# Slot budget of the shared 4 KiB working tiles in the convolution, merge and output phase of a hybrid attention layer

A Trainium2 kernel in Tile, reviewed for correctness before it was run.

## The reference

~~~python
import jax, jax.numpy as jnp
from jax import lax
import numpy as np
D_MODEL = 1024
BATCH = 1
SEQ = 1024
DEPTH = 1
GRID_W = 64
CTX_LEN = 256
D_BRANCH = D_MODEL // 2
NA_HEAD_DIM = 64
NA_HEADS = D_BRANCH // NA_HEAD_DIM
WIN_ROWS = 8
WIN_COLS = 16
Q_COLS = 16
BAND_COLS = min(Q_COLS + WIN_COLS, GRID_W)
SHORT_CONV_W = 3
CONF_CONV_W = 31
N_BRANCH = 3
EPS = 1e-6
NEG_INF = -1e30
A_Q = 0 * D_BRANCH
A_K = 1 * D_BRANCH
A_V = 2 * D_BRANCH
A_Z = 3 * D_BRANCH
B_B = 4 * D_BRANCH
B_C = 5 * D_BRANCH
B_V = 6 * D_BRANCH
B_Z = 7 * D_BRANCH
C_GLU = 8 * D_BRANCH
C_Z = 10 * D_BRANCH
GATES = 11 * D_BRANCH
D_IN = GATES + N_BRANCH * D_MODEL
kernel_name = 'hybrid_na_shortconv_conformer_dit'
def rms_norm(x, g):
    x32 = x.astype(jnp.float32)
    y = x32 * lax.rsqrt(jnp.mean(x32 * x32, axis=-1, keepdims=True) + EPS)
    return (y * g.astype(jnp.float32)).astype(x.dtype)
def layer_norm(x, g, b):
    x32 = x.astype(jnp.float32)
    mu = jnp.mean(x32, axis=-1, keepdims=True)
    var = jnp.mean(jnp.square(x32 - mu), axis=-1, keepdims=True)
    y = (x32 - mu) * lax.rsqrt(var + EPS) * g.astype(jnp.float32) + b.astype(jnp.float32)
    return y.astype(x.dtype)
def dw_conv(x, w):
    k = w.shape[0]
    return lax.conv_general_dilated(
        x, w[:, None, :].astype(x.dtype), window_strides=(1,),
        padding=[((k - 1) // 2, k // 2)],
        dimension_numbers=('NWC', 'WIO', 'NWC'),
        feature_group_count=x.shape[-1])
def modulate(x, cond, norm_g, w_ada, b_ada):
    shift, scale, gate = jnp.split(jax.nn.silu(cond) @ w_ada + b_ada, 3, axis=-1)
    if cond.ndim == 2:
        shift, scale, gate = shift[:, None], scale[:, None], gate[:, None]
    return rms_norm(x, norm_g) * (1 + scale) + shift, gate
def heads(t):
    return t.reshape(t.shape[:-1] + (NA_HEADS, NA_HEAD_DIM))
def na_query(z, qn_g):
    return rms_norm(heads(z[..., A_Q:A_K]), qn_g) * NA_HEAD_DIM ** -0.5
def na_kv(zkv, kn_g):
    return rms_norm(heads(zkv[..., :D_BRANCH]), kn_g), heads(zkv[..., D_BRANCH:])
def neighbourhood_attention(q, k, v, kc, vc, rpb):
    bsz, seq, n_h, hd = q.shape
    rows = seq // GRID_W
    win_r = min(WIN_ROWS, rows)
    n_cb = GRID_W // Q_COLS
    qg = q.reshape(bsz, rows, n_cb, Q_COLS, n_h, hd)
    kg = k.reshape(bsz, rows, GRID_W, n_h, hd)
    vg = v.reshape(bsz, rows, GRID_W, n_h, hd)
    qcol = jnp.arange(GRID_W).reshape(n_cb, Q_COLS)
    col_start = jnp.clip(qcol - WIN_COLS // 2, 0, GRID_W - WIN_COLS)
    band_start = jnp.clip(jnp.arange(n_cb) * Q_COLS - WIN_COLS // 2, 0, GRID_W - BAND_COLS)
    band_cols = band_start[:, None] + jnp.arange(BAND_COLS)
    rel = band_cols[:, None, :] - col_start[:, :, None]
    col_valid = (rel >= 0) & (rel < WIN_COLS)
    dcol = jnp.clip(band_cols[:, None, :] - qcol[:, :, None], -(WIN_COLS - 1), WIN_COLS - 1) + WIN_COLS - 1
    n_loc = win_r * BAND_COLS
    def row_block(r):
        rs = jnp.clip(r - win_r // 2, 0, rows - win_r)
        q_r = lax.dynamic_index_in_dim(qg, r, axis=1, keepdims=False)
        k_r = lax.dynamic_slice_in_dim(kg, rs, win_r, axis=1)
        v_r = lax.dynamic_slice_in_dim(vg, rs, win_r, axis=1)
        kb = k_r[:, :, band_cols]
        vb = v_r[:, :, band_cols]
        s_loc = jnp.einsum('bcqhd,brcmhd->bhcqrm', q_r, kb).astype(jnp.float32)
        drow = rs + jnp.arange(win_r) - r + WIN_ROWS - 1
        bias = jnp.transpose(rpb[:, drow][:, :, dcol], (0, 2, 3, 1, 4))
        s_loc = jnp.where(col_valid[:, :, None, :], s_loc + bias.astype(jnp.float32), NEG_INF)
        s_ctx = jnp.einsum('bcqhd,blhd->bhcql', q_r, kc).astype(jnp.float32)
        s = jnp.concatenate([s_loc.reshape(bsz, n_h, n_cb, Q_COLS, n_loc), s_ctx], axis=-1)
        p = jax.nn.softmax(s, axis=-1).astype(v.dtype)
        p_loc = p[..., :n_loc].reshape(bsz, n_h, n_cb, Q_COLS, win_r, BAND_COLS)
        p_ctx = p[..., n_loc:]
        return (jnp.einsum('bhcqrm,brcmhd->bcqhd', p_loc, vb)
                + jnp.einsum('bhcql,blhd->bcqhd', p_ctx, vc))
    out = lax.map(row_block, jnp.arange(rows))
    return jnp.moveaxis(out, 0, 1).reshape(bsz, seq, n_h * hd)
def context_attention(qc, kc, vc):
    s = jnp.einsum('blhd,bmhd->bhlm', qc, kc).astype(jnp.float32)
    p = jax.nn.softmax(s, axis=-1).astype(vc.dtype)
    o = jnp.einsum('bhlm,bmhd->blhd', p, vc)
    return o.reshape(o.shape[:2] + (NA_HEADS * NA_HEAD_DIM,))
def short_conv_branch(z, w_conv):
    bg, cg, val, gz = z[..., B_B:B_C], z[..., B_C:B_V], z[..., B_V:B_Z], z[..., B_Z:C_GLU]
    return bg * dw_conv(cg * val, w_conv) * jax.nn.silu(gz)
def conformer_branch(z, w_conv, b_conv, ln_g, ln_b):
    a, g = z[..., C_GLU:C_GLU + D_BRANCH], z[..., C_GLU + D_BRANCH:C_Z]
    u = dw_conv(a * jax.nn.sigmoid(g), w_conv) + b_conv
    u = jax.nn.silu(layer_norm(u, ln_g, ln_b))
    return u * jax.nn.silu(z[..., C_Z:GATES])
def merge_branches(z, ya, yb, yc, w_out_a, w_out_b, w_out_c, w_o):
    ga, gb, gc = jnp.split(jax.nn.sigmoid(z[..., GATES:]), N_BRANCH, axis=-1)
    m = ga * (ya @ w_out_a) + gb * (yb @ w_out_b) + gc * (yc @ w_out_c)
    return m @ w_o
def hybrid_layer(x, xc, c, c_ctx, lp, update_ctx):
    h, gate = modulate(x, c, lp['norm_g'], lp['w_ada'], lp['b_ada'])
    hc, gate_c = modulate(xc, c_ctx, lp['norm_g'], lp['w_ada'], lp['b_ada'])
    z = h @ lp['w_in']
    if update_ctx:
        zc = hc @ lp['w_in']
        kc, vc = na_kv(zc[..., A_K:A_Z], lp['k_norm_g'])
    else:
        kc, vc = na_kv(hc @ lp['w_in'][:, A_K:A_Z], lp['k_norm_g'])
    q = na_query(z, lp['q_norm_g'])
    k, v = na_kv(z[..., A_K:A_Z], lp['k_norm_g'])
    ya = neighbourhood_attention(q, k, v, kc, vc, lp['rpb']) * jax.nn.silu(z[..., A_Z:B_B])
    yb = short_conv_branch(z, lp['conv_short_w'])
    yc = conformer_branch(z, lp['conv_conf_w'], lp['conv_conf_b'], lp['ln_conf_g'], lp['ln_conf_b'])
    x = x + gate * merge_branches(z, ya, yb, yc, lp['w_out_a'], lp['w_out_b'], lp['w_out_c'], lp['w_o'])
    if update_ctx:
        qc = na_query(zc, lp['q_norm_g'])
        yac = context_attention(qc, kc, vc) * jax.nn.silu(zc[..., A_Z:B_B])
        ybc = short_conv_branch(zc, lp['conv_short_w'])
        ycc = conformer_branch(zc, lp['conv_conf_w'], lp['conv_conf_b'], lp['ln_conf_g'], lp['ln_conf_b'])
        xc = xc + gate_c * merge_branches(zc, yac, ybc, ycc, lp['w_out_a'], lp['w_out_b'], lp['w_out_c'], lp['w_o'])
    return x, xc
def setup_inputs(seed: int = 0) -> dict:
    key = jax.random.key(seed)
    ks = jax.random.split(key, 20)
    def nrm(k, shape, scale):
        return jax.random.normal(k, shape, jnp.float32) * scale
    return {
        'x': nrm(ks[0], (BATCH, SEQ, D_MODEL), 1.0),
        'c': nrm(ks[1], (BATCH, D_MODEL), 1.0),
        'ctx': nrm(ks[2], (BATCH, CTX_LEN, D_MODEL), 1.0),
        'c_ctx': nrm(ks[3], (D_MODEL,), 1.0),
        'norm_g': 1.0 + nrm(ks[4], (DEPTH, D_MODEL), 0.05),
        'w_ada': nrm(ks[5], (DEPTH, D_MODEL, 3 * D_MODEL), D_MODEL ** -0.5),
        'b_ada': nrm(ks[6], (DEPTH, 3 * D_MODEL), 0.02),
        'w_in': nrm(ks[7], (DEPTH, D_MODEL, D_IN), D_MODEL ** -0.5),
        'q_norm_g': 1.0 + nrm(ks[8], (DEPTH, NA_HEAD_DIM), 0.05),
        'k_norm_g': 1.0 + nrm(ks[9], (DEPTH, NA_HEAD_DIM), 0.05),
        'rpb': nrm(ks[10], (DEPTH, NA_HEADS, 2 * WIN_ROWS - 1, 2 * WIN_COLS - 1), 0.1),
        'conv_short_w': nrm(ks[11], (DEPTH, SHORT_CONV_W, D_BRANCH), SHORT_CONV_W ** -0.5),
        'conv_conf_w': nrm(ks[12], (DEPTH, CONF_CONV_W, D_BRANCH), CONF_CONV_W ** -0.5),
        'conv_conf_b': nrm(ks[13], (DEPTH, D_BRANCH), 0.02),
        'ln_conf_g': 1.0 + nrm(ks[14], (DEPTH, D_BRANCH), 0.05),
        'ln_conf_b': nrm(ks[15], (DEPTH, D_BRANCH), 0.02),
        'w_out_a': nrm(ks[16], (DEPTH, D_BRANCH, D_MODEL), D_BRANCH ** -0.5),
        'w_out_b': nrm(ks[17], (DEPTH, D_BRANCH, D_MODEL), D_BRANCH ** -0.5),
        'w_out_c': nrm(ks[18], (DEPTH, D_BRANCH, D_MODEL), D_BRANCH ** -0.5),
        'w_o': nrm(ks[19], (DEPTH, D_MODEL, D_MODEL), D_MODEL ** -0.5),
    }
def reference(x, c, ctx, c_ctx, norm_g, w_ada, b_ada, w_in, q_norm_g, k_norm_g, rpb,
              conv_short_w, conv_conf_w, conv_conf_b, ln_conf_g, ln_conf_b,
              w_out_a, w_out_b, w_out_c, w_o):
    xc = ctx
    for l in range(DEPTH):
        lp = {
            'norm_g': norm_g[l], 'w_ada': w_ada[l], 'b_ada': b_ada[l], 'w_in': w_in[l],
            'q_norm_g': q_norm_g[l], 'k_norm_g': k_norm_g[l], 'rpb': rpb[l],
            'conv_short_w': conv_short_w[l], 'conv_conf_w': conv_conf_w[l],
            'conv_conf_b': conv_conf_b[l], 'ln_conf_g': ln_conf_g[l], 'ln_conf_b': ln_conf_b[l],
            'w_out_a': w_out_a[l], 'w_out_b': w_out_b[l], 'w_out_c': w_out_c[l], 'w_o': w_o[l],
        }
        x, xc = hybrid_layer(x, xc, c, c_ctx, lp, update_ctx=(l < DEPTH - 1))
    return x
_drawn_inputs = setup_inputs
def setup_inputs(seed=0):
    import zlib
    import numpy as np
    out = dict(_drawn_inputs(seed))
    spreads = {}
    factors = {'ctx': 3.369,
     'q_norm_g': 8.0,
     'k_norm_g': 8.0,
     'rpb': 49.503,
     'conv_conf_b': 8.0,
     'ln_conf_g': 7.172,
     'ln_conf_b': 27.228}
    for name, (base, spread) in spreads.items():
        noise = np.random.default_rng([zlib.crc32(name.encode()), seed]).standard_normal(out[name].shape)
        drawn = base * np.exp(spread * noise) if base else spread * noise
        out[name] = __import__('jax').numpy.asarray(drawn.astype(out[name].dtype))
    for name, factor in factors.items():
        out[name] = (out[name] * factor).astype(out[name].dtype)
    return out
~~~

## The kernel before

This version deadlocked:

~~~text
DeadlockException: Deadlock detected!
Tile yal_8556 (needed by I-8559, InstTensorTensor from kernel.py::553) is waiting for a slot of tag 'big' of pool 'bp' (bufs=20); all of that tag's slots are held by cv0_6415, cv1_6898, cv2_7396, cv3_7790, mt_7493, mt_7542, mt_7659, mt_7780, mt_7906, mt_8027, mt_8148, mt_8269, yah_8519, yah_8531, yah_8543, yah_8555, yain_8551, yal_8520, yal_8532, yal_8544.
Tile zps_8923 (needed by I-8924, InstMatmult from kernel.py::82) is waiting for a slot of tag 'x' of pool 'ps_x' (bufs=6); all of that tag's slots are held by ops_8647, ops_8662, ops_8761, ops_8776, ops_8875, ops_8890.
Tile wh_9027 (needed by I-9028, InstTensorCopy from kernel.py::67) is waiting for a slot of tag 'wh' (without tag= or offset=, a tile's tag is its name) of pool 'w' (bufs=9); all of that tag's slots are held by wh_8639, wh_8753, wh_8867, wh_8907, wh_8913, wh_8919, wh_8975, wh_8981, wh_9021.
Tile wr_9093 (needed by I-9094, InstDMACopy from kernel.py::65) is waiting for a slot of tag 'wr' (without tag= or offset=, a tile's tag is its name) of pool 'w' (bufs=3); all of that tag's slots are held by wr_9025, wr_9031, wr_9087.
If the tiles on a line above must be live at the same time, raise bufs= for their tag or give some of them another tag.
  line 806, in kernel: nc = build(ins)
  line 799, in build: with tile.TileContext(nc, schedule_with_timeline_sim=True) as tc:
~~~

Parts that the change does not touch are left out, as marked.

~~~python
from contextlib import ExitStack
import concourse.bass as bass
import concourse.tile as tile
from concourse import mybir
from concourse._compat import with_exitstack
from concourse.masks import make_identity
F32 = mybir.dt.float32
F32R = mybir.dt.float32r
BF16 = mybir.dt.bfloat16
AF = mybir.ActivationFunctionType
ALU = mybir.AluOpType
AX = mybir.AxisListType
PSUM = bass.MemoryType.PSUM
DRAM = bass.MemoryType.DRAM
P = 128
D = 1024
KT = 8
S = 1024
L = 256
EPS = 1e-6
HD = 64
IMG_W = 48
TYPE_OFF = (0, 288, 672)
MASK_N = 960
MASK_PAD = 1024
WARM = 10
NT = 2
ROWS = 14
LAG = 3
EARLY = 6
RAW1 = 6
CTX_AT = (8, 3, 3, 3)
ZB_AHEAD = 3
LO_POOL, LO_POOL2, W_POOL = (7,), (4, 5, 6, 7), (0, 1, 2, 4, 5, 6)
CTX_ROWS = {0: 1, 1: 2, 2: 3, 3: 4, 4: 5, 5: 6, 6: 7, 7: 7}
@with_exitstack
def tile_hybrid(ctx: ExitStack, tc, x, xT, cx, cond, crow, ng, w_ada, b_ada, wqkv, wz,
# ... lines 38 to 40 left out
    cst = ctx.enter_context(tc.tile_pool(name="cst", bufs=1))
    hp_pool = ctx.enter_context(tc.tile_pool(name="hT", bufs=1))
    wp = ctx.enter_context(tc.tile_pool(name="w", bufs=9))
    dram = ctx.enter_context(tc.tile_pool(name="dram", bufs=1, space=DRAM))
    mctx = ExitStack()
    ps_m = mctx.enter_context(tc.tile_pool(name="ps_m", bufs=2, space=PSUM))
    ps_q = mctx.enter_context(tc.tile_pool(name="ps_q", bufs=1, space=PSUM))
    cst.tile([P, 56], F32, name="pad0")
    ident = cst.tile([P, P], F32, name="ident")
    make_identity(nc, ident)
    ones = cst.tile([P, P], F32, name="ones")
    pool.memset(ones, 1.0)
    half_neg = cst.tile([P, 8], F32, name="half_neg")
    pool.memset(half_neg, -0.5)
    def const(src, shape, name):
        t = cst.tile(shape, F32, name=name)
        nc.sync.dma_start(t, src)
        return t
    def rsqrt_mean(dst, ss, n, k):
        pool.tensor_scalar(out=dst, in0=ss, scalar1=1.0 / n, scalar2=EPS, op0=ALU.mult, op1=ALU.add)
        pool.tensor_tensor(out=dst, in0=dst, in1=half_neg[:, :k], op=ALU.pow)
    def split_chunk(src, n, lo_eng, raw=None):
        if raw is None:
            raw = wp.tile([P, 384], F32, tag="wr", name="wr", bufs=3)
            nc.sync.dma_start(raw[:, :n], src)
        hi = wp.tile([P, 384], F32R, tag="wh", name="wh")
        act.copy(hi[:, :n], raw[:, :n])
        lo = wp.tile([P, 384], F32R, tag="wl", name="wl")
        state["lo"] = lo_eng.tensor_tensor(out=lo[:, :n], in0=raw[:, :n], in1=hi[:, :n].bitcast(F32), op=ALU.subtract)
        return hi, lo
    def load_w(src, kts, lo_eng):
        parts = []
        for k0 in range(0, kts, 3):
            n = min(3, kts - k0)
            hi, lo = split_chunk(src[:, k0 * P : (k0 + n) * P], n * P, lo_eng)
            for i in range(n):
                parts.append((hi[:, i * P : (i + 1) * P], lo[:, i * P : (i + 1) * P]))
        return parts
    def mm3(ps, terms):
        n = len(terms)
# ... lines 81 to 84 left out
    def qkv_weights(hp):
        return [split_chunk(wqkv[hp, :, k * 384 : (k + 1) * 384], 384, (dve, pool)[k % 2]) for k in range(KT)]
    vd = [dram.tile([S, P], F32, name=f"vd{i}") for i in range(4)]
    yad = [dram.tile([P, S], F32, name=f"yad{i}") for i in range(4)]
    ud = [dram.tile([P, S], F32, name=f"ud{i}") for i in range(4)]
    zad = [dram.tile([P, S], F32, name=f"zad{i}") for i in range(4)]
    zbd = [dram.tile([P, S], F32, name=f"zbd{i}") for i in range(ZB_AHEAD)]
    ZA, BG, CG, BV, BZ, CA, CGL, CZ, GT = 0, 4, 8, 12, 16, 20, 24, 28, 32
    B512 = [slice(0, 512), slice(512, 1024)]
    state = {}
    qg8 = cst.tile([P, 1], F32, name="qg8")
    kgn = cst.tile([P, 1], F32, name="kgn")
    def qkv(hp, w=None, cts=None, first=(), psc=None, mid=None):
        w = w or qkv_weights(hp)
        qT = a1.tile([P, S], F32, tag="qT", name="qT")
        kT = a1.tile([P, 8, P], F32, tag="kT", name="kT")
        kcT = a1.tile([P, L], F32, tag="kcT", name="kcT")
        tms = []
        def image(ts):
            for t in ts:
# ... lines 105 to 107 left out
                else:
                    ps = ps_m.tile([P, 512], F32, tag="m", name="ps")
                    mm3(ps[:, :384], [(hcols(0, k, sl), hcols(1, k, sl), w[k][0], w[k][1]) for k in range(KT)])
                tm = a1.tile([P, 256], F32, tag="tm", name="tm", bufs=5)
                raw = a1.tile([P, 384], F32, tag="raw", name="raw", bufs=3)
# ... lines 113 to 116 left out
                if t % 4 == 3:
                    hf = t // 4
                    ps = ps_q.tile([P, 512], F32, tag="q", name="psq")
# ... lines 120 to 123 left out
                    ps = ps_q.tile([P, 512], F32, tag="q", name="psk")
# ... lines 125 to 129 left out
        def values():
            vb = a1.tile([P, 8, P], F32, tag="vb", name="vb")
            vsrc = vd[hp].rearrange("(r j c) d -> j r c d", r=16, j=8, c=8)
            for j in range(8):
                nc.sync.dma_start(vb[:, j, :], vsrc[j])
            return vb
        def context():
            vc = [a1.tile([P, 2, P], F32R, tag=f"vc{h}", name="vc") for h in range(2)]
            pc = psc or [ps_m.tile([P, 512], F32, tag="m", name="psc"), ps_q.tile([P, 512], F32, tag="q", name="psc")]
            for k in range(KT):
                if cts:
                    cht = cts[k // 2][:, k % 2]
                else:
                    cht = a1.tile([P, 2 * L], F32R, tag="cht", name="cht", bufs=4)
# ... lines 144 to 151 left out
            pst_ = ps_q.tile([P, 512], F32, tag="q", name="pskc")
            for t in range(2):
                tm = a1.tile([P, 256], F32, tag="tm", name="tmc", bufs=5)
                raw = a1.tile([P, 384], F32, tag="raw", name="rawc", bufs=3)
# ... lines 156 to 164 left out
            act.activation(kcT, pst_[:, :L], AF.Identity, scale=kgn)
            return vc
        if mid:
            image(range(8))
# ... lines 169 to 176 left out
    def norm(ps, dst, n):
        sq = a1.tile([P, 256], F32, tag="sqh", name="sqh", bufs=1)
        act.activation(sq[:, : n * HD], ps, AF.Square)
        ss = cst.tile([P, 4], F32, tag="ssh", name="ssh", bufs=3)
# ... lines 181 to 184 left out
    hlf = [[hp_pool.tile([P, 2, 512], F32R, name=f"ha{k}") for k in range(KT)]]
    def hcols(part, k, sl):
        o = sl.start // 512
        return hlf[o][k][:, part, sl.start - o * 512 : sl.stop - o * 512]
    rp = ctx.enter_context(tc.tile_pool(name="rp", bufs=6, side="right"))
    chd = dram.tile([KT, P, 2 * L], F32, name="chd")
    def tmp(name="tmp"):
        return rp.tile([P, 512], F32, tag="tmp", name=name)
    a1ctx = ExitStack()
    a1 = a1ctx.enter_context(tc.tile_pool(name="a1", bufs=1))
    A_t = cst.tile([P, KT, 2], F32, name="A_t")
    B_t = cst.tile([P, KT, 2], F32, name="B_t")
# ... lines 197 to 199 left out
    def glu_steps(i, load=None):
# ... lines 201 to 203 left out
        for b in range(2):
            ps = ps_m.tile([P, 512], F32, tag="m", name="gps")
# ... lines 206 to 211 left out
        for b in range(2):
            ps = ps_m.tile([P, 512], F32, tag="m", name="aps")
# ... lines 214 to 216 left out
    with tc.tile_pool(name="st", bufs=1) as st, tc.tile_pool(name="ps_t", bufs=1, space=PSUM) as pst:
        zr = rp.tile([P, 512], F32R, tag="tmp", name="zr")
        dve.tensor_copy(zr, half_neg[:, 0:1].broadcast_to([P, 512]))
        warm = pst.tile([P, 512], F32, tag="t", name="warm", bufs=NT)
        for i in range(WARM):
            pe.matmul(warm, zr[:, :P], zr, start=True, stop=True)
        def row4k(name, dt=F32):
            return st.tile([P, D], dt, tag="row", name=name, bufs=ROWS)
        def four(t):
            return t.rearrange("p (a b n) -> p a b n", a=2, b=2)
        def two(t):
            return t.rearrange("p (a n) -> p a n", a=2)
        cond_t = const(cond, [P, KT, 2], "cond_t")
        sig = cst.tile([P, KT, 2], F32, name="sig")
        act.activation(sig, cond_t, AF.Sigmoid)
        dve.tensor_tensor(out=cond_t, in0=cond_t, in1=sig, op=ALU.mult)
        def silu_rows(i):
            r = row4k("sc1") if i else st.tile([P, D], F32, name="sc")
            for h in range(2):
                ps = pst.tile([P, 512], F32, tag="t", name="c_ps", bufs=NT)
# ... lines 237 to 240 left out
                else:
                    dve.tensor_copy(r[:, B512[h]], ps)
            return four(r)
        def load_w_ada(k):
            ws = []
            for j in (1, 0):
                w = four(hp_pool.tile([P, D], F32, tag=f"hb{7 - 2 * k - j}", name="wada") if 2 * k + j < EARLY else row4k("wada"))
                nc.sync.dma_start(w, four(w_ada[j, k]))
                ws.append(w)
            return ws
        def load_x(src, t, x_):
            nc.sync.dma_start(x_, four(src[t * P : (t + 1) * P, :]))
            return x_
        def normed(xt, eng=dve):
            sq = st.tile([P, 2, 2, 256], BF16, tag="sq", name="sq")
            ss = st.tile([P, 1], F32, tag="ss", name="ss", bufs=2)
            act.activation(sq, xt, AF.Square, accum_out=ss)
            rs = st.tile([P, 1], F32, tag="rs", name="rs", bufs=2)
            rsqrt_mean(rs, ss, D, 1)
            eng.tensor_scalar(out=xt, in0=xt, scalar1=rs, scalar2=None, op0=ALU.mult)
            return xt
        def modulated(k, tiles, i, hi, lo, on=act, sub=dve):
            n = len(tiles) * P
            pt = pst.tile([P, 512], F32, tag="t", name="xT_ps", bufs=NT)
# ... lines 265 to 268 left out
            xh = st.tile([P, 512], F32, tag="xh", name="xh", bufs=3)
# ... lines 270 to 277 left out
        b1 = cst.tile([P, KT], F32, name="b1")
        pool.tensor_scalar(out=b1, in0=b_t[:, 8:16], scalar1=1.0, scalar2=None, op0=ALU.add)
        x0 = [load_x(x, t, four(a1.tile([P, D], F32, tag=("qT", "kT", "vb")[t], name="xt")) if t < 3 else four(row4k("xt"))) for t in range(4)]
        wa = [load_w_ada(0)]
        scx = silu_rows(1)
        first = [ps_m.tile([P, 512], F32, tag="m", name="ps") for t in range(2)]
        first += [pst.tile([P, 512], F32, tag="k", name="ps", bufs=3) for t in range(3)]
        first.append(ps_q.tile([P, 512], F32, tag="q", name="ps"))
        dx = st.tile([P, KT, 2], F32, name="dx")
        w0 = []
        def image_ada(k):
            junk = st.tile([P, 2, 2, 256], BF16, tag="junk", name="junk", bufs=1)
            da = st.tile([P, 2], F32, tag="da", name="da", bufs=2)
# ... lines 291 to 295 left out
        def ctx_ada(i):
            k, j = i // 2, i % 2
            w, d = wa[k][j], dx[:, k, j : j + 1]
            if i not in CTX_ROWS:
                junk = st.tile([P, 2, 2, 256], BF16, tag="junk", name="junk", bufs=1)
                dve.scalar_tensor_tensor(out=junk, in0=w, scalar=1.0, in1=scx, op0=ALU.mult, op1=ALU.mult, accum_out=d)
            else:
                pool.tensor_tensor(out=w, in0=w, in1=scx, op=ALU.mult)
                sq = st.tile([P, 2, 2, 256], BF16, tag="sq", name="sq")
# ... lines 305 to 316 left out
        def second(k):
            hlf[1].append(hp_pool.tile([P, 2, 512], F32R, tag=f"hb{k}", name=f"hb{k}"))
# ... lines 319 to 354 left out
        pool.tensor_tensor(out=A_t[:, :, 1], in0=dx[:, :, 0], in1=b1, op=ALU.add)
        pool.tensor_tensor(out=A_t[:, :, 1], in0=A_t[:, :, 1], in1=ng_t, op=ALU.mult)
        pool.tensor_tensor(out=B_t[:, :, 1], in0=dx[:, :, 1], in1=b_t[:, :8], op=ALU.add)
        ch0 = []
        def load_rows(src):
            hi, lo = row4k("ghi", F32R), row4k("glo", F32R)
            for o in range(0, D, 384):
                sl = slice(o, min(o + 384, D))
                raw = wp.tile([P, 384], F32, tag="wr", name="wr", bufs=3)
                n = sl.stop - o
                nc.sync.dma_start(raw[:, :n], src[:, sl])
                act.copy(hi[:, sl], raw[:, :n])
                dve.tensor_tensor(out=lo[:, sl], in0=raw[:, :n], in1=hi[:, sl].bitcast(F32), op=ALU.subtract)
            return [(hi[:, k * P : k * P + P], lo[:, k * P : k * P + P]) for k in range(KT)]
        def context_h():
            for k in range(0, KT, 2):
                c = two(row4k("ch0", F32R))
                for i in range(2):
                    modulated(k + i, xc, 1, c[:, i, :L], c[:, i, L:], dve, pool)
                nc.sync.dma_start(chd[k : k + 2].rearrange("k p n -> p k n"), c.bitcast(F32))
                ch0.append(c)
        def middle():
            g = glu_steps(0, load_rows)
            for c in (0, 1, 0):
                context_h() if c else next(g, None)
        w1raw = []
        for k in range(0, RAW1, 2):
            r = row4k("w1raw")
            nc.sync.dma_start(r[:, :768], wqkv[1, :, k * 384 : k * 384 + 768])
            w1raw += [r[:, :384], r[:, 384:768]]
        qkv(0, w0, ch0, first, [pst.tile([P, 512], F32, tag="k", name="psc", bufs=3) for _ in range(2)], middle)
        w1 = [split_chunk(wqkv[1, :, k * 384 : k * 384 + 384], 384, (dve, pool)[k % 2], w1raw[k] if k < RAW1 else None)
              for k in range(KT)]
    with tc.tile_pool(name="at", bufs=1, reuse_waits="tile") as at, \
            tc.tile_pool(name="ps_s", bufs=1, space=PSUM) as ps_s, \
            tc.tile_pool(name="ps_p", bufs=2, space=PSUM) as ps_p:
        mk = []
        mka = at.tile([P, 2, MASK_PAD], BF16, name="mka")
        for hf in range(2):
            m = mka[:, hf]
            for i in range(3):
                o, n = TYPE_OFF[i], (288, 384, 288)[i]
                mt_ = tmp("mt_")
                nc.sync.dma_start(mt_[:, :n], mask[hf, :, o : o + n])
                act.copy(m[:, o : o + n], mt_[:, :n])
            mk.append(m)
        qlz = []
        for h in range(2):
            t = at.tile([P, S], F32R, name=f"qlz{h}")
            pool.memset(t[HD - h * HD : P - h * HD].bitcast(F32), 0.0)
            qlz.append(t)
        pbuf = []
        for i in range(4):
            t = at.tile([P, 768], F32, name=f"pbuf{i}")
            pad = t[:, :512].rearrange("p (j m) -> p j m", j=4)
            pool.memset(pad[:, :, 96:] if i % 2 == 0 else pad[:, :, :32], 0.0)
            pbuf.append(t)
        def stacks(hp, h):
            qT, kT, kcT, vb, vc = state[hp]
            hs = slice(h * HD, h * HD + HD)
            os = slice(HD - h * HD, P - h * HD)
            qd = at.tile([P, S], F32R, tag=f"qd{h}", name="qd")
            ql = qlz[h]
            ks = at.tile([P, 8, P], F32R, tag=f"ks{h}", name="ks")
            kc = at.tile([P, L], F32R, tag=f"kc{h}", name="kc")
            vs = at.tile([P, 8, P], F32R, tag=f"vs{h}", name="vs")
            dve.tensor_copy(qd[hs], qT[hs])
            dve.tensor_copy(qd[os], qT[hs])
            dve.tensor_tensor(out=ql[hs], in0=qT[hs], in1=qd[hs].bitcast(F32), op=ALU.subtract)
            act.copy(kc[hs], kcT[hs])
            dve.tensor_tensor(out=kc[os], in0=kcT[hs], in1=kc[hs].bitcast(F32), op=ALU.subtract)
            act.copy(ks[hs], kT[hs])
            dve.tensor_tensor(out=ks[os], in0=kT[hs], in1=ks[hs].bitcast(F32), op=ALU.subtract)
            act.copy(vs[:, :, hs], vb[:, :, hs])
            pool.tensor_tensor(out=vs[:, :, os], in0=vb[:, :, hs], in1=vs[:, :, hs].bitcast(F32), op=ALU.subtract)
            return qd, ql, ks, kc, vs, vc[h]
        def attend(hp):
            ya = at.tile([P, 16, 64], F32, tag="ya", name="ya", bufs=1)
            for h in range(2):
                head = 2 * hp + h
                qd, ql, ks, kc, vs, vc = stacks(hp, h)
                hs = slice(h * HD, h * HD + HD)
                os = slice(HD - h * HD, P - h * HD)
                vt = []
                for hf in range(2):
                    v = at.tile([P, 12, IMG_W], F32, tag="vimg", name="vimg", bufs=2)
                    nc.sync.dma_start(v, rpbs[head, :, 4 - 4 * hf : 16 - 4 * hf])
                    vt.append(v)
                for cb in range(4):
                    j0, j1 = max(0, 2 * cb - 1), min(8, 2 * cb + 3)
                    n = j1 - j0
                    ty = (0, 1, 1, 2)[cb]
                    jj = j0 - (2 * cb - 1)
                    pts = []
                    for hf in range(2):
                        bias = at.tile([P, 384], F32, tag="bias", name="bias", bufs=3)
                        bv = bias[:, : n * 96].rearrange("p (j r c) -> p j r c", j=n, r=12)
                        iv = vt[hf][:, :, jj * 8 : (jj + n) * 8].rearrange("p r (j c) -> p j r c", j=n)
                        mv = mk[hf][:, TYPE_OFF[ty] : TYPE_OFF[ty] + n * 96].rearrange("p (j r c) -> p j r c", j=n, r=12)
                        pool.tensor_tensor(out=bv, in0=mv, in1=iv, op=ALU.subtract)
                        sl = ps_s.tile([P, 512], F32, tag="sl", name="sl")
                        sc = ps_s.tile([P, 512], F32, tag="sc", name="sc")
                        qs = slice(hf * 512 + cb * P, hf * 512 + cb * P + P)
                        rs = slice(hf * 32, hf * 32 + 96)
                        slv = sl[:, : n * 96].rearrange("p (j m) -> p j m", j=n)
                        pe.matmul(sc[:, :L], qd[:, qs], kc, start=True, stop=False)
                        pe.matmul(sc[:, :L], ql[:, qs], kc, start=False, stop=True)
                        pe.matmul(slv, qd[:, qs], ks[:, j0:j1, rs], start=True, stop=False)
                        pe.matmul(slv, ql[:, qs], ks[:, j0:j1, rs], start=False, stop=True)
                        mn = cst.tile([P, 4], F32, tag="mn", name="mn", bufs=4)
                        dve.tensor_reduce(out=mn[:, 0:1], in_=sc[:, :L], axis=AX.X, op=ALU.min)
                        pt = pbuf[(cb % 2) * 2 + hf]
                        pl = pt[:, :512].rearrange("p (j m) -> p j m", j=4)[:, :n, rs]
                        dve.tensor_tensor_reduce(pl, slv, bias[:, : n * 96].rearrange("p (j m) -> p j m", j=n),
                                                 1.0, mn[:, 0:1], ALU.add, ALU.min, mn[:, 1:2])
                        act.activation(pt[:, 512:768], sc[:, :L], AF.Exp, bias=mn[:, 1:2], scale=-1.0, accum_out=mn[:, 2:3])
                        act.activation(pl, pl, AF.Exp, bias=mn[:, 1:2], scale=-1.0, accum_out=mn[:, 3:4])
                        dve.tensor_tensor(out=mn[:, 0:1], in0=mn[:, 2:3], in1=mn[:, 3:4], op=ALU.add)
                        dve.reciprocal(out=mn[:, 0:1], in_=mn[:, 0:1])
                        dve.tensor_scalar(out=pl, in0=pl, scalar1=mn[:, 0:1], scalar2=None, op0=ALU.mult)
                        dve.tensor_scalar(out=pt[:, 512:768], in0=pt[:, 512:768], scalar1=mn[:, 0:1], scalar2=None, op0=ALU.mult)
                        pts.append(pt)
                    chunks = [(c * P, vs[:, j0 + c, :]) for c in range(n)] + [(512 + t * P, vc[:, t, :]) for t in range(2)]
                    py = ps_s.tile([P, 512], F32, tag="py", name="py")
                    for g in range(0, n + 2, 2):
                        m = min(2, n + 2 - g)
                        pp = ps_p.tile([P, 512], F32, tag="pp", name="pp")
                        for c in range(m):
                            o = chunks[g + c][0]
                            for hf in range(2):
                                pe.transpose(out=pp[:, c * 256 + hf * P : c * 256 + hf * P + P],
                                             in_=pts[hf][:, o : o + P], identity=ident)
                        ph = at.tile([P, 512], F32R, tag="ph", name="ph", bufs=3)
                        act.copy(ph[:, : m * 256], pp[:, : m * 256])
                        plo = at.tile([P, 512], F32R, tag="plo", name="plo", bufs=3)
                        dve.tensor_tensor(out=plo[:, : m * 256], in0=pp[:, : m * 256], in1=ph[:, : m * 256].bitcast(F32), op=ALU.subtract)
                        for c in range(m):
                            a = chunks[g + c][1]
                            cs_ = slice(c * 256, c * 256 + 256)
                            pe.matmul(py[:, :256], a, ph[:, cs_], start=g + c == 0, stop=False)
                            pe.matmul(py[:, :256], a, plo[:, cs_], start=False, stop=g + c == n + 1)
                    yl = at.tile([P, 256], F32, tag="yl", name="yl", bufs=2)
                    act.copy(yl[hs], py[os, :256])
                    dve.tensor_tensor(out=ya[hs, :, cb * 16 : cb * 16 + 16],
                                      in0=py[hs, :256].rearrange("p (r c) -> p r c", c=16),
                                      in1=yl[hs].rearrange("p (r c) -> p r c", c=16), op=ALU.add)
            nc.sync.dma_start(yad[hp], ya.rearrange("p r c -> p (r c)"))
        def silu_out(ct, dst):
            w = load_w(wz[ct], KT, pool)
            for b in range(2):
                ps = ps_m.tile([P, 512], F32, tag="m", name="zaps")
                mm3(ps, [(w[k][0], w[k][1], hcols(0, k, B512[b]), hcols(1, k, B512[b])) for k in range(KT)])
                t = tmp("flt")
                act.activation(t, ps, AF.Sigmoid)
                dve.tensor_tensor(out=t, in0=ps, in1=t, op=ALU.mult)
                nc.sync.dma_start(dst[:, B512[b]], t)
        for hp in range(4):
            attend(hp)
            if hp < 3:
                qkv(hp + 1, w1 if hp == 0 else None)
            if hp < 3:
                glu(hp + 1)
        for i in range(4):
            silu_out(ZA + i, zad[i])
        for i in range(ZB_AHEAD):
            silu_out(BZ + i, zbd[i])
        ahead = {}
        for dm in range(2):
            w = load_w(wz[GT + KT + dm], KT, pool)
            ahead[1, dm] = []
            for b in range(2):
                ps = ps_m.tile([P, 512], F32, tag="m", name="gps")
                mm3(ps, [(w[k][0], w[k][1], hcols(0, k, B512[b]), hcols(1, k, B512[b])) for k in range(KT)])
                t = tmp("gsig")
                act.activation(t, ps, AF.Sigmoid)
                ahead[1, dm].append(t)
    mctx.close()
    a1ctx.close()
    bp = ctx.enter_context(tc.tile_pool(name="bp", bufs=1, reuse_waits="tile"))
    ps_x = ctx.enter_context(tc.tile_pool(name="ps_x", bufs=6, space=PSUM, reuse_waits="tile"))
    ps_l = ctx.enter_context(tc.tile_pool(name="ps_l", bufs=2, space=PSUM, reuse_waits="tile"))
    cnt = [0]
    def zproj(ct):
        w = load_w(wz[ct], KT, pool if ct % 2 else dve)
        banks = []
        for b in range(2):
            ps = ps_x.tile([P, 512], F32, tag="x", name="zps")
            sl = slice(b * 512, b * 512 + 512)
            mm3(ps, [(w[k][0], w[k][1], hcols(0, k, sl), hcols(1, k, sl)) for k in range(KT)])
            banks.append(ps)
        return banks
    def silu(ps):
        t = tmp("sg")
        act.activation(t, ps, AF.Sigmoid)
        dve.tensor_tensor(out=t, in0=ps, in1=t, op=ALU.mult)
        return t
    def split(hi, lo, src, eng):
        act.copy(hi, src)
        eng.tensor_tensor(out=lo, in0=src, in1=hi.bitcast(F32), op=ALU.subtract)
    def big(name, n=S, dt=F32):
        return bp.tile([P, n], dt, tag="big", name=name, bufs=20)
    def ytile(name):
        return big(name, dt=F32R)
    cf_t = const(cf, [P, 4, 31], "cf_t")
    cfb_t = const(cfb, [P, 4], "cfb_t")
    lng_t = const(lng, [P, 4], "lng_t")
    lnb_t = const(lnb, [P, 4], "lnb_t")
    cs_t = const(cs, [P, 4, 3], "cs_t")
    cst.tile([P, 16], F32, name="pad1")
    onesr = cst.tile([P, P], F32R, name="onesr")
    cst.tile([P, 112], F32, name="pad2")
    act.copy(onesr, ones)
    cv = []
    def conv_steps():
        for i in range(4):
            u = bp.tile([P, 1152], F32, tag="u", name="upad", bufs=4)
            pool.memset(u[:, 0:15], 0.0)
            pool.memset(u[:, 1039:1056], 0.0)
            nc.sync.dma_start(u[:, 15:1039], ud[i])
            y = big(f"cv{i}")
            cv.append(y)
            dve.tensor_scalar(out=y, in0=u[:, 0:S], scalar1=cf_t[:, i, 0:1], scalar2=cfb_t[:, i : i + 1], op0=ALU.mult, op1=ALU.add)
            yield
            for j in range(1, 31):
                dve.scalar_tensor_tensor(out=y, in0=u[:, j : j + S], scalar=cf_t[:, i, j : j + 1], in1=y, op0=ALU.mult, op1=ALU.add)
                yield
    conv = conv_steps()
    def conv_step(n):
        for _ in range(n):
            next(conv, None)
    gate = cst.tile([P, KT], F32, name="gate")
    cr = big("cr")
    nc.sync.dma_start(cr, crow[0:1, :].broadcast_to([P, D]))
    crs = big("crs")
    act.activation(crs, cr, AF.Sigmoid)
    pool.tensor_tensor(out=crs, in0=crs, in1=cr, op=ALU.mult)
    for k in range(KT):
        gw = big("gw")
        nc.sync.dma_start(gw, w_ada[2, k])
        dve.tensor_tensor_reduce(gw, gw, crs, 1.0, 0.0, ALU.mult, ALU.add, gate[:, k : k + 1])
    dve.tensor_tensor(out=gate, in0=gate, in1=b_t[:, 16:24], op=ALU.add)
    mt = [None] * KT
    mfin = []
    def merge(br, ys):
        for dm in range(KT):
            gs = ahead.get((br, dm))
            if gs is None:
                g = zproj(GT + br * KT + dm)
            w = load_w(wout[br, dm], 4, dve if dm % 2 else pool)
            if br == 1:
                mt[dm] = big("mt")
                conv_step(8)
            if gs is None:
                gs = []
                for b in range(2):
                    t = tmp("gsig")
                    act.activation(t, g[b], AF.Sigmoid)
                    gs.append(t)
            for b in range(2):
                sl = B512[b]
                ps = ps_x.tile([P, 512], F32, tag="x", name="ops")
                mm3(ps, [(w[k][0], w[k][1], ys[k][0][:, sl], ys[k][1][:, sl]) for k in range(4)])
                if br == 1:
                    dve.tensor_tensor(out=mt[dm][:, sl], in0=ps, in1=gs[b], op=ALU.mult)
                else:
                    dve.tensor_tensor(out=gs[b], in0=ps, in1=gs[b], op=ALU.mult)
                    (pool if br == 0 else dve).tensor_tensor(out=mt[dm][:, sl], in0=mt[dm][:, sl], in1=gs[b], op=ALU.add)
            if br == 2:
                mh = big("mh", dt=F32R)
                ml = big("ml", dt=F32R)
                for b in range(2):
                    split(mh[:, B512[b]], ml[:, B512[b]], mt[dm][:, B512[b]], dve)
                mfin.append((mh, ml))
    yb_s = []
    for i in range(4):
        u = bp.tile([P, 1152], F32, tag="u", name="bu", bufs=4)
        pool.memset(u[:, 0:1], 0.0)
        pool.memset(u[:, 1025:1026], 0.0)
        conv_step(4)
        c = zproj(CG + i)
        cc = []
        for b in range(2):
            t = tmp("cg")
            act.copy(t, c[b])
            cc.append(t)
        conv_step(4)
        v = zproj(BV + i)
        for b in range(2):
            dve.tensor_tensor(out=u[:, 1 + b * 512 : 513 + b * 512], in0=v[b], in1=cc[b], op=ALU.mult)
        y = big("by")
        dve.tensor_scalar(out=y, in0=u[:, 0:S], scalar1=cs_t[:, i, 0:1], scalar2=None, op0=ALU.mult)
        for j in (1, 2):
            dve.scalar_tensor_tensor(out=y, in0=u[:, j : j + S], scalar=cs_t[:, i, j : j + 1], in1=y, op0=ALU.mult, op1=ALU.add)
        conv_step(4)
        g = zproj(BG + i)
        for b in range(2):
            dve.tensor_tensor(out=y[:, B512[b]], in0=g[b], in1=y[:, B512[b]], op=ALU.mult)
        conv_step(4)
        if i >= ZB_AHEAD:
            z = zproj(BZ + i)
        yh, yl_ = ytile("ybh"), ytile("ybl")
        for b in range(2):
            if i < ZB_AHEAD:
                t = tmp("zb")
                nc.sync.dma_start(t, zbd[i][:, B512[b]])
            else:
                t = silu(z[b])
            pool.tensor_tensor(out=t, in0=t, in1=y[:, B512[b]], op=ALU.mult)
            split(yh[:, B512[b]], yl_[:, B512[b]], t, dve)
        yb_s.append((yh, yl_))
    merge(1, yb_s)
    conv_step(200)
    def ltmp(name):
        return bp.tile([P, 512], F32, tag="ltmp", name=name, bufs=2)
    def col_sums(src_fn):
        res = []
        for b in range(2):
            ps = ps_l.tile([P, 512], F32, tag="l", name="sums")
            for i in range(4):
                s = src_fn(i, b)
                hi = bp.tile([P, 512], F32R, tag="lnh", name="lnh", bufs=2)
                lo = bp.tile([P, 512], F32R, tag="lnl", name="lnl", bufs=2)
                split(hi, lo, s, dve)
                pe.matmul(ps, onesr, hi, start=i == 0, stop=False)
                pe.matmul(ps, onesr, lo, start=False, stop=i == 3)
            res.append(ps)
        return res
    sums = col_sums(lambda i, b: cv[i][:, B512[b]])
    for b in range(2):
        for i in range(4):
            dve.scalar_tensor_tensor(out=cv[i][:, B512[b]], in0=sums[b], scalar=-1.0 / 512, in1=cv[i][:, B512[b]], op0=ALU.mult, op1=ALU.add)
    def square(i, b):
        t = ltmp("sq")
        act.activation(t, cv[i][:, B512[b]], AF.Square)
        return t
    sums = col_sums(square)
    var = cst.tile([P, KT], F32, name="var")
    for b in range(2):
        for t in range(4):
            j = ltmp("junk")
            dve.tensor_tensor_reduce(j[:, :P], sums[b][:, t * P : (t + 1) * P], ident, 1.0, 0.0, ALU.mult, ALU.add,
                                     var[:, b * 4 + t : b * 4 + t + 1])
    rsqrt_mean(var, var, 512, KT)
    for b in range(2):
        ps = ps_l.tile([P, 512], F32, tag="l", name="rstd")
        for t in range(4):
            j = ltmp("diag")
            dve.tensor_scalar(out=j[:, :P], in0=ident, scalar1=var[:, b * 4 + t : b * 4 + t + 1], scalar2=None, op0=ALU.mult)
            pe.matmul(ps[:, t * P : (t + 1) * P], ones, j[:, :P], start=True, stop=True)
        for i in range(4):
            c = cv[i][:, B512[b]]
            dve.tensor_tensor(out=c, in0=ps, in1=c, op=ALU.mult)
            dve.tensor_scalar(out=c, in0=c, scalar1=lng_t[:, i : i + 1], scalar2=lnb_t[:, i : i + 1], op0=ALU.mult, op1=ALU.add)
            t = ltmp("lsg")
            act.activation(t, c, AF.Sigmoid)
            pool.tensor_tensor(out=c, in0=c, in1=t, op=ALU.mult)
    ya_s = []
    for i in range(4):
        ya, za_ = big("yain"), big("zain")
        nc.sync.dma_start(ya, yad[i])
        nc.sync.dma_start(za_, zad[i])
        yh, yl_ = ytile("yah"), ytile("yal")
        for b in range(2):
            pool.tensor_tensor(out=ya[:, B512[b]], in0=za_[:, B512[b]], in1=ya[:, B512[b]], op=ALU.mult)
            split(yh[:, B512[b]], yl_[:, B512[b]], ya[:, B512[b]], dve)
        ya_s.append((yh, yl_))
    merge(0, ya_s)
    ys = []
    for i in range(4):
        z = zproj(CZ + i)
        yh, yl_ = ytile("ych"), ytile("ycl")
        for b in range(2):
            t = silu(z[b])
            pool.tensor_tensor(out=t, in0=t, in1=cv[i][:, B512[b]], op=ALU.mult)
            split(yh[:, B512[b]], yl_[:, B512[b]], t, dve)
        ys.append((yh, yl_))
    merge(2, ys)
    for dm in range(KT):
        w = load_w(wo[dm], KT, pool if dm % 2 else dve)
        xr = big("xr")
        nc.sync.dma_start(xr, xT[dm])
        for b in range(2):
            ps = ps_x.tile([P, 512], F32, tag="x", name="fin")
            sl = B512[b]
            mm3(ps, [(w[k][0], w[k][1], mfin[k][0][:, sl], mfin[k][1][:, sl]) for k in range(KT)])
            o = tmp("o")
            dve.scalar_tensor_tensor(out=o, in0=ps, scalar=gate[:, dm : dm + 1], in1=xr[:, sl], op0=ALU.mult, op1=ALU.add)
            nc.sync.dma_start(out[dm, :, sl], o)
def _mask():
    import numpy as np
    m = np.zeros((2, P, MASK_N), np.float32)
    for hf in range(2):
        for ty, cb in enumerate((0, 1, 3)):
            j0, j1 = max(0, 2 * cb - 1), min(8, 2 * cb + 3)
            r = np.arange(8)[:, None] + 8 * hf
            kr = np.arange(12)[None, :] + 4 * hf
            rs = np.clip(r - 4, 0, 8)
            okr = (kr >= rs) & (kr < rs + 8)
            c = np.arange(16)[:, None] + 16 * cb
            kc = np.arange(j0 * 8, j1 * 8)[None, :]
            st = np.clip(c - 8, 0, 48)
# ... lines 756 to 758 left out
            m[hf, :, TYPE_OFF[ty] : TYPE_OFF[ty] + n] = np.where(ok, 0.0, 1e30).reshape(P, n)
    return m
def arrays(i):
    import numpy as np
# ... lines 763 to 769 left out
    return {
# ... lines 771 to 783 left out
        "qg": c(np.tile(a["q_norm_g"][0], 2).reshape(P, 1)),
        "kg": c(np.tile(a["k_norm_g"][0], 2).reshape(P, 1)),
# ... lines 786 to 793 left out
def build(ins):
    import concourse.bacc as bacc
    nc = bacc.Bacc("TRN2", target_bir_lowering=False, num_devices=1, dynamic_dma_scratch_size=1024)
    aps = {n: nc.dram_tensor(f"in_{n}", v.shape, F32, kind="ExternalInput").ap() for n, v in ins.items()}
    out = nc.dram_tensor("out_0", (KT, P, S), F32, kind="ExternalOutput").ap()
    with tile.TileContext(nc, schedule_with_timeline_sim=True) as tc:
        tile_hybrid(tc, **aps, out=out)
    return nc
def kernel(**inputs):
    from concourse.bass_utils import run_bass_kernel_spmd
# ... lines 804 to 806 left out
    r = run_bass_kernel_spmd(nc, [{f"in_{n}": v for n, v in ins.items()}], core_ids=[0])
    return np.ascontiguousarray(r.results[0]["out_0"].reshape(D, S).T).reshape(1, S, D)
~~~

## The change

After attention, the kernel runs the short convolution, the conformer convolution, three gated merges and the output projection. It draws nearly all of its [128, 1024] fp32 tiles from one rotating tag, `big`, in pool `bp`. This revision sets that tag to 19 slots, which makes the pool 4 KiB per partition smaller. Convolution accumulators, merge accumulators and split hi/lo operands are meant to share those slots as their lifetimes end, and Tile supplies the waits.

~~~diff
--- before.py
+++ after.py
@@ -551,9 +551,9 @@
     def split(hi, lo, src, eng):
         act.copy(hi, src)
         eng.tensor_tensor(out=lo, in0=src, in1=hi.bitcast(F32), op=ALU.subtract)
     def big(name, n=S, dt=F32):
-        return bp.tile([P, n], dt, tag="big", name=name, bufs=20)
+        return bp.tile([P, n], dt, tag="big", name=name, bufs=19)
     def ytile(name):
         return big(name, dt=F32R)
     cf_t = const(cf, [P, 4, 31], "cf_t")
     cfb_t = const(cfb, [P, 4], "cfb_t")
~~~

## The check

The check is the build for the chip, then a run in the instruction-level simulator with its race detector on. The run must end, and the outputs must be finite and agree with the reference within bounds. The ways it can end:

A. it passes
B. a data race: two accesses to the same memory (SBUF, PSUM or DRAM) that nothing orders, a PSUM bank conflict among them
C. a semaphore race: a wait that different increments can meet, or an increment or clear that is not ordered with a wait and can change what the wait sees
D. deadlock or hang: instructions wait on each other for ever, whether the build finds the cycle, the simulator stops, or the run times out
E. NaN or inf turns up in an output or on the way
F. wrong values: finite, but they differ from the reference by more than the check allows
G. a read of memory that was never written or still holds another tile's data, or an access out of bounds
H. the build refuses the kernel: no space, an operand or instruction that the hardware rules do not allow, or a check of the builder such as low-precision accumulation
I. the chip stops the program with an error

## The review, before the run

The only edit is `bufs=20` to `bufs=19` in `big`. Arithmetic, shapes, dtypes, DMAs and PSUM use are unchanged, so the question is whether the live `big` tiles fit in 19 slots. The report on the earlier version already shows that tag as the first starved one, with 20 slots.

**Live set at the ya loop (least trust: the fourth trip of `for i in range(4)` that fills `ya_s`).**
- `cv`: 4 tiles. Their last reader is `pool.tensor_tensor(out=t, in0=t, in1=cv[i][:, B512[b]], op=ALU.mult)`, after `merge(0, ya_s)`. It needs `zproj(CZ + i)`, whose PSUM tiles share tag `x` and are first written after the `ops` tiles of `merge(0)`. So `cv` cannot retire early.
- `mt`: 8 tiles. They are first written in `merge(1, yb_s)`, accumulated into by `merge(0)` and `merge(2)`, and read by the final split. All 8 stay live.
- `yah`/`yal`: 2 per trip. Every `ops` product in `merge(0)` runs `for k in range(4)`, so it needs all four pairs. No pair is released before the fourth exists.

The base is 4 + 8 = 12, which leaves 7 of 19 slots.

**Trip count with 19 slots.**
- i=0 and i=1 fit and leave 12 + 4 = 16 held.
- i=2: `yain` and `zain` make 18, `yah` makes 19. Once both pool multiplies finish, `zain` frees its slot and `yal` takes it. `yain` then frees its slot, and 18 are held.
- i=3: `yain` makes 19. `zain` has no slot. The multiply `in0=za_[:, B512[b]], in1=ya[:, B512[b]]` needs `zain`. `yain` cannot retire until that multiply and the split have run.

The six held ya tiles wait for `merge(0)`, which waits for the fourth pair. `cv` and `mt` wait behind that. The cycle is closed.

**Cross-check with 20 slots.** The same count lets `zain` in at 20. It retires, `yah` takes its slot, and `yal` starves with `yain` still held. That is exactly the reported list: 4 cv, 8 mt, 4 yah, 3 yal, 1 yain. The model therefore matches the tool. The true minimum is 21, because the last `yal` is written while its source `yain` is being read. 19 is two short.

**Can reordering rescue it?** Tiles of one tag get slots in code order of first write. `cv` and `mt` are first written before the ya tiles, and the `ych`/`ycl` tiles come after them. No ready instruction frees a `big` slot.

**Other pressure on the tag.**
- `merge(1)`: 4 cv + 8 yb + 8 mt = 20, so `mt[7]` must wait for a yb tile. The dm=7, b=1 matmuls need no `big` slot and can run first, so this waits but does not lock.
- `merge(2)`: `mh`/`ml` can wait until the remaining `ops` matmuls release `ych`/`ycl`, since the `mt` additions are in place. Then at most 14 + 1 + 2 = 17 are held.
- Output loop: 16 `mfin` tiles leave 3 slots for `xr`, which is enough.
- Gate setup and yb loop: well below 19.

**Secondary waiters.** The starved `x`, `wh` and `wr` tags in the report follow from `ops` tiles waiting for ya operands. They are consequences and need no separate repair.

**Checked and unaffected.**
- Space: the pool shrinks, and the larger version already reached slot scheduling.
- PSUM: each `ops` group has its own `ps_x` tile, and evacuations are ordered through the tile.
- Races and semaphores: Tile generates them, and no manual synchronization is touched.
- Uninitialised reads: the `u` pads are memset, and a DMA (`upad`) or `dve.tensor_tensor` (`bu`) fills the rest of the columns that the convolutions read before use.
- Numerics: the hi/lo split path is unchanged, and execution is not reached.

Chances: A 1%, B 0.5%, C 0.5%, D 96%, E 0.3%, F 0.5%, G 0.2%, H 0.8%, I 0.2%.

Forecast: D.

## The result

The version deadlocked.

~~~text
DeadlockException: Deadlock detected!
Tile zain_8552 (needed by I-8554, InstDMACopy from kernel.py::715) is waiting for a slot of tag 'big' of pool 'bp' (bufs=19); all of that tag's slots are held by cv0_6415, cv1_6898, cv2_7396, cv3_7790, mt_7493, mt_7542, mt_7659, mt_7780, mt_7906, mt_8027, mt_8148, mt_8269, yah_8519, yah_8531, yah_8543, yain_8551, yal_8520, yal_8532, yal_8544.
Tile zps_8923 (needed by I-8924, InstMatmult from kernel.py::82) is waiting for a slot of tag 'x' of pool 'ps_x' (bufs=6); all of that tag's slots are held by ops_8647, ops_8662, ops_8761, ops_8776, ops_8875, ops_8890.
Tile wh_9027 (needed by I-9028, InstTensorCopy from kernel.py::67) is waiting for a slot of tag 'wh' (without tag= or offset=, a tile's tag is its name) of pool 'w' (bufs=9); all of that tag's slots are held by wh_8639, wh_8753, wh_8867, wh_8907, wh_8913, wh_8919, wh_8975, wh_8981, wh_9021.
Tile wr_9093 (needed by I-9094, InstDMACopy from kernel.py::65) is waiting for a slot of tag 'wr' (without tag= or offset=, a tile's tag is its name) of pool 'w' (bufs=3); all of that tag's slots are held by wr_9025, wr_9031, wr_9087.
If the tiles on a line above must be live at the same time, raise bufs= for their tag or give some of them another tag.
  line 806, in kernel: nc = build(ins)
  line 799, in build: with tile.TileContext(nc, schedule_with_timeline_sim=True) as tc:
~~~

## The repair

A later version passed the same check. Against the failing version:

~~~diff
--- before.py
+++ after.py
@@ -546,34 +546,34 @@
     def silu(ps):
         t = tmp("sg")
         act.activation(t, ps, AF.Sigmoid)
         dve.tensor_tensor(out=t, in0=ps, in1=t, op=ALU.mult)
         return t
     def split(hi, lo, src, eng):
         act.copy(hi, src)
         eng.tensor_tensor(out=lo, in0=src, in1=hi.bitcast(F32), op=ALU.subtract)
     def big(name, n=S, dt=F32):
-        return bp.tile([P, n], dt, tag="big", name=name, bufs=19)
+        return bp.tile([P, n], dt, tag="big", name=name, bufs=22)
     def ytile(name):
         return big(name, dt=F32R)
     cf_t = const(cf, [P, 4, 31], "cf_t")
     cfb_t = const(cfb, [P, 4], "cfb_t")
     lng_t = const(lng, [P, 4], "lng_t")
     lnb_t = const(lnb, [P, 4], "lnb_t")
     cs_t = const(cs, [P, 4, 3], "cs_t")
     cst.tile([P, 16], F32, name="pad1")
     onesr = cst.tile([P, P], F32R, name="onesr")
     cst.tile([P, 112], F32, name="pad2")
     act.copy(onesr, ones)
     cv = []
     def conv_steps():
         for i in range(4):
-            u = bp.tile([P, 1152], F32, tag="u", name="upad", bufs=4)
+            u = bp.tile([P, 1152], F32, tag="u", name="upad", bufs=2)
             pool.memset(u[:, 0:15], 0.0)
             pool.memset(u[:, 1039:1056], 0.0)
             nc.sync.dma_start(u[:, 15:1039], ud[i])
             y = big(f"cv{i}")
             cv.append(y)
             dve.tensor_scalar(out=y, in0=u[:, 0:S], scalar1=cf_t[:, i, 0:1], scalar2=cfb_t[:, i : i + 1], op0=ALU.mult, op1=ALU.add)
             yield
             for j in range(1, 31):
                 dve.scalar_tensor_tensor(out=y, in0=u[:, j : j + S], scalar=cf_t[:, i, j : j + 1], in1=y, op0=ALU.mult, op1=ALU.add)
@@ -621,19 +621,19 @@
                     (pool if br == 0 else dve).tensor_tensor(out=mt[dm][:, sl], in0=mt[dm][:, sl], in1=gs[b], op=ALU.add)
             if br == 2:
                 mh = big("mh", dt=F32R)
                 ml = big("ml", dt=F32R)
                 for b in range(2):
                     split(mh[:, B512[b]], ml[:, B512[b]], mt[dm][:, B512[b]], dve)
                 mfin.append((mh, ml))
     yb_s = []
     for i in range(4):
-        u = bp.tile([P, 1152], F32, tag="u", name="bu", bufs=4)
+        u = bp.tile([P, 1152], F32, tag="u", name="bu", bufs=2)
         pool.memset(u[:, 0:1], 0.0)
         pool.memset(u[:, 1025:1026], 0.0)
         conv_step(4)
         c = zproj(CG + i)
         cc = []
         for b in range(2):
             t = tmp("cg")
             act.copy(t, c[b])
             cc.append(t)
~~~

## Which parts matter

Each of these was run through the same check:

- only the part of the repair at lines 555 to 555 (from `return bp.tile([P, n], dt, tag="big", name=name, bufs=19)`) of the failing version: was refused by the build ("ValueError: Not enough space for pool "bp" with 118 kb per partition, max_allocated=0 in MemoryType.SB. There was 111.625 kb per partition left /   Pool allocated at kernel.py:533 /   line 806, in kernel: nc = build(ins)")
- only the part of the repair at lines 570 to 570 (from `u = bp.tile([P, 1152], F32, tag="u", name="upad", bufs=4)`) of the failing version: was refused by the build ("AssertionError: In a pool, same tags must have the same bufs, align_bytes and offset, but bufs 2 != 4 or align_bytes 32 != 32 or offset None != None for u /   line 800, in build: tile_hybrid(tc, **aps, out=out) /   line 633, in tile_hybrid: conv_step(4)")
- only the part of the repair at lines 630 to 630 (from `u = bp.tile([P, 1152], F32, tag="u", name="bu", bufs=4)`) of the failing version: was refused by the build ("AssertionError: In a pool, same tags must have the same bufs, align_bytes and offset, but bufs 4 != 2 or align_bytes 32 != 32 or offset None != None for u /   line 800, in build: tile_hybrid(tc, **aps, out=out) /   line 633, in tile_hybrid: conv_step(4)")
- the repair without its part at lines 555 to 555 (from `return bp.tile([P, n], dt, tag="big", name=name, bufs=19)`) of the failing version: deadlocked, as before
- the repair without its part at lines 570 to 570 (from `u = bp.tile([P, 1152], F32, tag="u", name="upad", bufs=4)`) of the failing version: was refused by the build ("AssertionError: In a pool, same tags must have the same bufs, align_bytes and offset, but bufs 4 != 2 or align_bytes 32 != 32 or offset None != None for u /   line 800, in build: tile_hybrid(tc, **aps, out=out) /   line 633, in tile_hybrid: conv_step(4)")
- the repair without its part at lines 630 to 630 (from `u = bp.tile([P, 1152], F32, tag="u", name="bu", bufs=4)`) of the failing version: was refused by the build ("AssertionError: In a pool, same tags must have the same bufs, align_bytes and offset, but bufs 2 != 4 or align_bytes 32 != 32 or offset None != None for u /   line 800, in build: tile_hybrid(tc, **aps, out=out) /   line 633, in tile_hybrid: conv_step(4)")

## Why

**The fault.** `big` gives one tag 19 slots: `return bp.tile([P, n], dt, tag="big", name=name, bufs=19)`. The loop that fills `ya_s` needs more slots at once than that. The previous version had 20 and deadlocked in the same loop, so the change moved the wrong way.

**What is live there.**
- The four `cv` tiles are last read after `merge(0, ya_s)`, by `pool.tensor_tensor(out=t, in0=t, in1=cv[i][:, B512[b]], op=ALU.mult)`.
- The eight `mt` tiles are written in `merge(1, yb_s)` and read until `merge(2, ys)`.
- Each trip adds a `yah`/`yal` pair. Every `ops` group in `merge(0)` takes `for k in range(4)`, so its PSUM tile stays open until the fourth pair exists. The six `x` slots let only three of the eight `dm` start, and the other five still have to read the first three pairs, so no pair is released before the fourth exists.

After three trips 4 + 8 + 6 = 18 slots are held.

**The message.** The `yah` numbers step by 12: 8519, 8531, 8543, and 8555 in the 20-slot report. `yain_8551` and `zain_8552` lie just before 8555, so they belong to the fourth trip. `yain_8551` comes first in code order and takes slot 19. `zain_8552` follows and has none. The multiply that would let `yain` retire reads both tiles. All other holders come earlier in code order, but they are released only by `merge(0)` or later code, which needs the fourth pair. That closes the cycle.

With 20 slots `zain` gets in, then retires. `yah_8555` takes its place, and `yal_8556` starves while `yain_8551` is still being read.

**The other lines of the message.** The six `ops` tiles are the first six of `merge(0)`, two per `dm`, and wait for the fourth pair. `zps_8923`, later in code order, waits for their slots in `x`. `wh_9027` and `wr_9093` come later still and wait behind unfinished products. The repair changes none of those tags, and the check passes, so they needed no repair of their own, although the full `x` tag is what keeps the later `dm` from reading the first three pairs.

**What the repair does.** `bufs=22` removes the cycle. In the fourth trip 18 held tiles plus `yain`, `zain`, `yah` and `yal` make exactly 22, so none of the four must wait for another to retire. This is a cure, since the 18, `yain`, `yah` and `yal` really must be live together; the slot for `zain` comes on top. The repair without this line still deadlocks.

The two `u` lines, `bufs=4` to `bufs=2`, pay for it:
- `big` at 22 slots takes 88 KiB.
- `u` at 4 slots of 4.5 KiB takes 18 KiB.
- `ltmp`, `lnh` and `lnl` take 4 KiB each, 12 KiB together.

That is 118 KiB against 111.625 left, which is the refusal printed for line 555 alone. Two `u` slots fewer give 109 KiB, which fits. The two `u` lines share one tag and must change together; either one alone, or the repair missing either one, stops on the assertion about equal `bufs`. They do nothing for the deadlock beyond making room.

**Not settled.** By the count, 21 slots are the fewest for this loop. With four `u` slots they would need 114 KiB, and with two, 105 KiB. Neither was run. The runs also do not show whether 19 slots would lock again in `merge(2)`, because the `ya` loop never finished.

## On a chip

The build stops, so no program reaches a chip, and the fault does its harm there. By the code, the same 19-slot waits carried into a program would never be met, and the Trainium skill's page "Debugging Trainium Hangs" lists an unsatisfiable set of dependencies as a cause of a hang; this was not run.

## The review in hindsight

The review named the right letter, loop and trip. The deciding step was the base count, "4 + 8 = 12, which leaves 7 of 19 slots", followed by trip-by-trip counting with `yain`, `zain`, `yah` and `yal` taken in the order of their first writes. It predicted that "`yain` makes 19. `zain` has no slot", which is the first line of the tool's message.

Running the same count with 20 slots and reproducing the earlier holder list tested the model before it was relied on. The review also closed the escape route through `cv`, by noting that `zproj(CZ + i)` shares tag `x` with the `ops` tiles of `merge(0)`. The message bears this out, with `x` full of `ops` tiles. It rightly said that the `x`, `wh` and `wr` waiters need no separate repair.

Two statements are firmer than their support. "No pair is released before the fourth exists" is right, but it does not follow from `for k in range(4)` alone: products with the first three pairs can run early, and it is the six `x` slots that stop most `dm` from doing so. The other is "The true minimum is 21". The count gives that for this loop only, and 21 was not run. Nor was the space for 21 weighed: with four `u` slots, 21 slots of `big` make a 114 KiB pool, more than the 111.625 KiB later reported. The forecast did not depend on it.

## What to carry to other kernels

When a slot count on a shared tag changes, list every tile of that tag that is live at the tightest loop, find the last reader of each in code order, and count the last trip tile by tile. A consumer that needs all of a loop's outputs before it can finish can keep every one of them past the loop's end, so count the loop's temporaries on top, and check which other tags, such as PSUM slots, stop its early reads from releasing any. If the count must rise, add up the whole pool in bytes as well, because the needed slots may fit only after another tag gives some up. When a tag is declared in several places, change its `bufs` in all of them together.
